# Transformer layers with several attention branches and streamed split weights

A Trainium2 kernel in raw Bass, and a series of changes to it. Each change is traced through the code, then its result is given.

The sync engine streams the weight matrices as chunks through four `raw` slots. For each chunk the Scalar engine makes a high part in `whi` and counts it on `hi_ready`, and the Vector engine makes the remainder in `wlo` and counts it on `lo_ready`. The Tensor engine multiplies both parts with split activations into the four blocks of `acc`, counting `block_done` and `chunk_used`, and the Vector engine evicts the blocks and returns them through `bank_free`. Attention work for the heads is interleaved between the chunks and uses the four blocks of `aux`, ordered by per-step semaphores such as `NA.s["pv"]` and `NA.s["done"]`. Loads are ordered by counts of 16 on semaphores such as `raw_landed` and `h_landed`, and a dependent access on the same engine is ordered by a drain or a semaphore.

## The inputs

The reference program's inputs, by name, type and shape:

~~~text
x: float32 [1, 256, 2048]
meta_tokens: float32 [16, 2048]
mix_norm_g: float32 [1, 2048]
w_in: float32 [1, 2048, 3904]
na_q_g: float32 [1, 128]
na_k_g: float32 [1, 128]
na_rpb: float32 [1, 8, 15, 31]
na_meta_bias: float32 [1, 8, 16]
mla_cq_g: float32 [1, 512]
mla_ckv_g: float32 [1, 256]
w_q_up: float32 [1, 512, 1536]
w_kv_up: float32 [1, 256, 2048]
mla_q_g: float32 [1, 192]
mla_k_g: float32 [1, 192]
na_out_g: float32 [1, 1024]
mla_out_g: float32 [1, 1024]
w_out: float32 [1, 2048, 2048]
ffn_norm_g: float32 [1, 2048]
w_gate: float32 [1, 2048, 5632]
w_up: float32 [1, 2048, 5632]
conv_w: float32 [1, 3, 5632]
conv_b: float32 [1, 5632]
w_down: float32 [1, 5632, 2048]
norm_mix_2: float32 [1, 2048]
norm_ffn_2: float32 [1, 2048]
w_in_2: float32 [1, 2048, 13312]
w_pool_2: float32 [1, 4, 256, 256]
pool_scale_2: float32 [1, 1024]
w_br_a_2: float32 [1, 1024, 2048]
w_br_b_2: float32 [1, 1024, 2048]
w_br_c_2: float32 [1, 1024, 2048]
w_out_2: float32 [1, 2048, 2048]
w_gate_2: float32 [1, 2048, 5632]
w_up_2: float32 [1, 2048, 5632]
w_down_2: float32 [1, 5632, 2048]
rel_bias_2: float32 [8, 32]
norm_final_2: float32 [2048]
~~~

## The kernel

This version passes the check below. Parts that the changes do not touch are left out, as marked.

~~~python
from contextlib import ExitStack
import numpy as np
import concourse.bass as bass
from concourse import mybir
F32 = mybir.dt.float32
F32R = mybir.dt.float32r
ACT = mybir.ActivationFunctionType
ALU = mybir.AluOpType
AX_X = mybir.AxisListType.X
P = 128
D = 2048
DB = D // P
META = 16
SEQ = 256
L = META + SEQ
Q0 = META - 2
NQ = L - Q0
QT = 3
QR = NQ // QT
KR = -(-L // 3)
KR2 = L - 2 * KR
LN_EXP = "natural_log_exp_and_others"
HEADS = 8
EPS = 1e-6
NEG = -1e30
FF = 5632
FFB = FF // P
GRID = 64
ROWS = SEQ // GRID
RPR, RPW = 15, 2 * GRID - 1
ROPE = 64
CQB, CKVB = 4, 2
MLA_QK = 192
WINDOWS = (2, 4, 8, 16)
DISTS = 2 * SEQ - 1
COPIES = 32
BUCKETS = 32
GC = 512
CE = 1024
RING = 4
WARM = 7
AHEAD = 2
CD = DB // 2
CF = FFB // 2
CH = HEADS // 2
VEC_SIZES = dict(mix_g=DB, ffn_g=DB, conv_w=3 * FFB, conv_b=FFB, cq_g=CQB, ckv_g=CKVB, na_q_g=1,
                 na_k_g=1, q_nope_g=1, q_rope_g=1, k_nope_g=1, k_rope_g=1, out_g=DB, mix2_g=DB,
                 ffn2_g=DB, final_g=DB, pool_scale=HEADS)
VEC = {name: sum(list(VEC_SIZES.values())[:i]) for i, name in enumerate(VEC_SIZES)}
NVEC = sum(VEC_SIZES.values())
class At:
    def __init__(self, n=0, g=0):
        self.n, self.g = n, g
    def past(self, chunks, groups):
        return At(self.n + chunks, self.g + groups)
class Turn:
    def __init__(self, at, i, chunks, groups):
        assert chunks % RING == 0
        self.first, self.i, self.chunks, self.groups = at, i, chunks, groups
def chunks_behind(at, j=0):
    return at.n + j if isinstance(at, At) else at.i * at.chunks + (at.first.n + j)
def groups_behind(at, per, j=0):
    return at.g * per + j if isinstance(at, At) else at.i * (at.groups * per) + (at.first.g * per + j)
def shifted(at, chunks, groups):
    if isinstance(at, At):
        return at.past(chunks, groups)
    return Turn(at.first.past(chunks, groups), at.i, at.chunks, at.groups)
def slot_of(at, j):
    return (at.n + j if isinstance(at, At) else at.first.n + j) % RING
def loads_of_slot(at, j):
    if isinstance(at, At):
        return (at.n + j) // RING + 1
    return at.i * (at.chunks // RING) + ((at.first.n + j) // RING + 1)
def build(nc, hT, wts, vecs, ident, ones, tril, triu, cos_sin, rp, meta_b, na_mask, relT, onehot,
          neg, inv_count, out):
    NCH = wts.shape[0]
    dist_dram = nc.dram_tensor("distances", (COPIES, HEADS, DISTS + 1), F32, kind="Internal").ap()
    with ExitStack() as ctx:
        def sb(name, shape, dt=F32):
            return ctx.enter_context(nc.sbuf_tensor(name, shape, dt))
        def sem(name):
            return ctx.enter_context(nc.semaphore(name))
# ... lines 83 to 100 left out
        BIG = 90496
        arena = (nc.sbuf_usable_end - BIG) // 32 * 32
        assert nc.sbuf_base <= arena
        def at(name, offset, shape, dt=F32):
            return nc.alloc_sbuf_tensor_at(name, shape, dt, offset=arena + offset)
# ... lines 106 to 158 left out
        SBN = 3 * P
# ... lines 160 to 169 left out
        ybh = at("ybh", 40960, [P, HEADS, SEQ], F32R)
        ybl = at("ybl", 49152, [P, HEADS, SEQ], F32R)
        msum = at("msum", T0, [P, DB, SEQ])
        mh = at("mh", 0, [P, DB, SEQ], F32R)
        ml = at("ml", T0, [P, DB, SEQ], F32R)
        acc = ctx.enter_context(nc.psum_tensor("acc", [P, 4, 512], F32))
        aux = ctx.enter_context(nc.psum_tensor("aux", [P, 4, 512], F32))
        cos_s, sin_s, kpe, kpe_sq = (tab[:, k, :] for k in range(4))
        kpe_g = quad_b[0:ROPE, 3, :]
        raw_landed = [sem(f"raw_landed{s}") for s in range(RING)]
        hi_ready, lo_ready = sem("hi_ready"), sem("lo_ready")
        chunk_used = sem("chunk_used")
        block_done = sem("block_done")
        bank_free = sem("bank_free")
        vec_landed, consts_landed, eps_ready = sem("vec_landed"), sem("consts_landed"), sem("eps_ready")
        h_landed = [sem(f"h_landed{q}") for q in range(4)]
        warm_ready = sem("warm_ready")
        xh_ready = sem("xh_ready")
        sq_ready, sq_used = sem("sq_ready"), sem("sq_used")
        x_ready = sem("x_ready")
        ss_ready, ss_sum, rs_ready = sem("ss_ready"), sem("ss_sum"), sem("rs_ready")
        lat_hi, lat_ready, lat_sum, lat_rs = sem("lat_hi"), sem("lat_ready"), sem("lat_sum"), sem("lat_rs")
        silu_in, silu_out = sem("silu_in"), sem("silu_out")
        act_hi, act_ready = sem("act_hi"), sem("act_ready")
        bias_landed, bias_masked, bias_free = sem("bias_landed"), sem("bias_masked"), sem("bias_free")
        dist_landed, dist_sum, dist_ready, dist_stored = (
            sem("dist_landed"), sem("dist_sum"), sem("dist_ready"), sem("dist_stored"))
        mask_landed, tables_landed = sem("mask_landed"), sem("tables_landed")
        pool_step, pool_ready = sem("pool_step"), sem("pool_ready")
        yb_hi, gate_out = sem("yb_hi"), sem("gate_out")
        m_sum, m_hi, m_ready = sem("m_sum"), sem("m_hi"), sem("m_ready")
        hg_ready, out_ready, stored = sem("hg_ready"), sem("out_ready"), sem("stored")
        STEPS = ("sqn", "sq", "sqa", "vc", "sums", "rs", "qk", "vtp", "vt", "scores", "sx", "exp", "p", "pt", "ptc", "ptd", "pv", "out", "done")
        S = {k: {s: sem(f"{k}_{s}") for s in STEPS} for k in ("na", "mla", "moba")}
        SB = {s: sem(f"sb_{s}") for s in ("copy", "z", "v", "zs", "ln", "sp", "cum", "u", "exp", "a", "pv", "out", "done")}
# ... lines 205 to 211 left out
        NA = Att("na", QR, QT, L, KR, float(P) ** -0.5, sx_na, pt_na, vt_na, osq_na, small_na, ss_na)
        MLA = Att("mla", QR, QT, L, KR, float(MLA_QK) ** -0.5, sx, pt, vt, osq, small, ss)
        MOBA = Att("moba", P, SEQ // P, SEQ, P, float(P) ** -0.5, sx, pt, vt, osq, small, ss)
        AT_CQ = At()
        AT_CKV = AT_CQ.past(CD, 1)
        AT_QUP = AT_CKV.past(CD, 1)
        AT_KVUP = AT_QUP.past(6, 3)
        AT_QKV = AT_KVUP.past(4, 4)
        AT_OUTB = AT_QKV.past(6 * CD, 6)
        AT_OUTA = AT_OUTB.past(4 * CH, 4)
        AT_FFN = AT_OUTA.past(4 * CH, 4)
        AT_DOWN = AT_FFN.past(11 * 2 * CD, 22)
        AT_IN2 = AT_DOWN.past(4 * CF, 4)
        AT_IN2S = AT_IN2.past(6 * CD, 6)
        AT_MERGEA = AT_IN2S.past(8 * CD, 8)
        AT_POOL = AT_MERGEA.past(4 * (CD + CH), 8)
        AT_MERGE = AT_POOL.past(2, 2)
# ... lines 229 to 231 left out
        AT_END = AT_DOWN2.past(4 * CF, 4)
        assert nc.sbuf_base <= arena
        assert AT_END.n + RING == NCH
        NCONST = 3 * 16
        NA_DMAS = 7
        MOBA_LOADS = 2 * (P // COPIES) * 16
        def flat(ap):
            return ap.rearrange("p e n -> p (e n)")
        block = ctx.enter_context(nc.Block())
        @block.sync
        def _(sp):
            def load(n, slot):
                sp.dma_start(raw[:, slot, :], wts[bass.ds(n, 1)].rearrange("c p f -> p (c f)"))\
                    .then_inc(raw_landed[slot], 16)
            sp.dma_start(vec[:], vecs).then_inc(vec_landed, 16)
            def load_h(q):
                sp.dma_start(h[:, 4 * q:4 * q + 4, :], hT[:, 4 * q:4 * q + 4, :]).then_inc(h_landed[q], 16)
            load_h(0)
            load(0, 0)
            sp.wait_ge(h_landed[0], 16)
            load(1, 1)
            load_h(1)
            load(2, 2)
            sp.wait_ge(h_landed[1], 16)
            load_h(2)
            load(3, 3)
            load_h(3)
            for dst, src in ((ones_s[:], ones), (ident_s[:], ident), (tab[:, 0:2, :], cos_sin)):
                sp.dma_start(dst, src).then_inc(consts_landed, 16)
            with sp.Fori(1, NCH // RING) as i:
                for s in range(RING):
                    sp.wait_ge(lo_ready, i * RING + (s + 1 - RING))
                    load(i * RING + s, s)
            for q in range(4):
                sp.wait_ge(out_ready, q + 1)
                sp.dma_start(out[:, 4 * q:4 * q + 4, :], h[:, 4 * q:4 * q + 4, META:L]).then_inc(stored, 16)
            sp.wait_ge(stored, 64)
        @block.gpsimd
        def _(pool):
            pool.dma_start(onehot_s[:], onehot).then_inc(dist_landed, 16)
            pool.dma_start(neg_s[:], neg).then_inc(dist_landed, 16)
            pool.dma_start(relT_s[:], relT).then_inc(dist_landed, 16)
            pool.dma_start(triu_s[:], triu).then_inc(tables_landed, 16)
            pool.dma_start(invc[:], inv_count).then_inc(tables_landed, 16)
            pool.wait_ge(dist_ready, 1)
# ... lines 277 to 281 left out
            pool.wait_ge(mask_landed, 16)
            with pool.Fori(0, HEADS) as i:
                pool.wait_ge(bias_free, i + 1)
                pool.dma_start(bias[0:QR, :, 0:META], bass.AP(meta_b.tensor, i * META, [[0, QR], [0, 3], [1, META]]))\
# ... lines 286 to 296 left out
                pool.wait_ge(bias_landed, i * (16 * NA_DMAS) + 16 * NA_DMAS)
                pool.tensor_tensor(bias[0:QR], bias[0:QR], mask_s[0:QR], ALU.add).then_inc(bias_masked, 1)
            pool.wait_ge(dist_stored, 16)
            pool.wait_ge(chunk_used, AT_IN2.n + 1)
# ... lines 301 to 312 left out
            def then(ins):
                steps[0] += 1
                ins.then_inc(pool_step, 1)
                pool.wait_ge(pool_step, steps[0])
# ... lines 317 to 333 left out
        def _(act):
            def high_part(at, j):
                j += AHEAD
                act.wait_ge(raw_landed[slot_of(at, j)], loads_of_slot(at, j) * 16)
                if not (isinstance(at, At) and at.n + j < RING):
                    act.wait_ge(chunk_used, chunks_behind(at, j - RING + 1))
                act.activation(whi[:, slot_of(at, j), :], raw[:, slot_of(at, j), :], ACT.Copy).then_inc(hi_ready, 1)
            def high_parts(at, count, first=0):
                for j in range(first, count):
                    high_part(at, j)
            def inv_rms(dst, src, n_features, wait, wait_n, done):
                act.wait_ge(wait, wait_n)
                act.activation(dst, src, ACT.Ln, scale=1.0 / n_features, bias=eps_s[:, 0:1])
                act.drain()
                act.activation(dst, dst, ACT.Exp, scale=-0.5).then_inc(done, 1)
            def residual(at, b0, gain, cols, dst_cols, chunks, first=0, ahead=False):
                high_parts(at, chunks, first)
                if ahead:
# ... lines 352 to 368 left out
            def copy_transposed(a, hd):
                act.wait_ge(a.s["pt"], hd + 1)
                r = a.kt[0][2]
                act.activation(a.pt[0:r, 0:2, 0:a.nq], aux[0:r, 0:2, 0:a.nq], ACT.Copy).then_inc(a.s["ptc"], 1)
            def copy_values_transposed(a):
                act.activation(flat(a.vt[0:KR, 0:2, :]), aux[0:KR, 3, 0:2 * P], ACT.Copy)
                act.activation(a.vt[0:KR2, 2, :], aux[0:KR2, 3, 2 * P:3 * P], ACT.Copy).then_inc(a.s["vt"], 1)
            def outputs(a, hd, dst, gain):
                act.wait_ge(a.s["pv"], hd + 1)
                act.activation(flat(dst[:, bass.ds(hd, 1), 0:NQ]), aux[:, 3, 0:NQ], ACT.Copy,
                               scale=vec[:, bass.ds(hd + gain, 1)])
                act.activation(a.osq[:], aux[:, 3, 0:NQ], ACT.Square).then_inc(a.s["out"], 1)
            def mla_squares(hd):
                act.activation(sq2[:, 0, :], flat(qnope[:, bass.ds(hd, 1), :]), ACT.Square)
                act.activation(sq2[:, 1, :], flat(knope[:, bass.ds(hd, 1), :]), ACT.Square).then_inc(MLA.s["sqn"], 1)
                act.activation(vc[:], flat(vmla[:, bass.ds(hd, 1), :]), ACT.Copy)
            def mla_rope_squares(hd):
                act.activation(sqr[:], flat(qrope[:, bass.ds(hd, 1), :]), ACT.Square)
                act.activation(qg[:], flat(qrope[:, bass.ds(hd, 1), :]), ACT.Copy,
                               scale=vec[0:ROPE, VEC["q_rope_g"]:VEC["q_rope_g"] + 1]).then_inc(MLA.s["sq"], 1)
            def na_squares(hd):
                act.wait_ge(bank_free, 4 + 4 * (AT_QKV.g + 3 * (hd // 4) + 2))
                act.activation(sq2_na[:], qkv[:, 0:2 * HEADS, :].rearrange("p (s e) n -> p s e n", e=HEADS)
                               [:, :, hd, :], ACT.Square).then_inc(NA.s["sq"], 1)
            def na_values(hd):
                act.wait_ge(bank_free, 4 + 4 * (AT_QKV.g + 3 * (hd // 4) + 3))
                act.activation(vc_na[:], qkv[:, 2 * HEADS + hd, :], ACT.Copy).then_inc(NA.s["vc"], 1)
            act.preload_act_table_set(LN_EXP)
            act.wait_ge(vec_landed, 16)
            act.wait_ge(eps_ready, 1)
            for q in range(4):
                act.wait_ge(h_landed[q], 16)
                for b in range(4 * q, 4 * q + 4):
                    act.activation(xh[:, b, :], h[:, b, :], ACT.Copy, scale=vec[:, VEC["mix_g"] + b:VEC["mix_g"] + b + 1])\
                        .then_inc(xh_ready, 1)
                if q == 0:
                    high_part(At(-AHEAD, 0), 0)
                    high_part(At(-AHEAD, 0), 1)
                else:
                    high_part(AT_CQ, 2 * q - 1)
                    act.wait_ge(sq_used, q)
                act.activation(quad_b[:, :, :], h[:, 4 * q:4 * q + 4, :], ACT.Square).then_inc(sq_ready, 1)
                high_part(AT_CQ, 2 * q)
            high_part(AT_CQ, CD - 1)
            inv_rms(rstd[:], aux[:, 3, 0:L], D, ss_sum, 1, rs_ready)
            def latent(at, k0, blocks, gain, c0):
                act.wait_ge(bank_free, groups_behind(at, 4, 4 + 4))
                for k in range(blocks):
                    act.activation(lath[:, k0 + k, c0:L], quad_a[:, k, c0:L], ACT.Copy,
                                   scale=vec[:, gain + k:gain + k + 1])
                return act.activation(quad_b[:, 0:blocks, c0:L], quad_a[:, 0:blocks, c0:L], ACT.Square)
            high_parts(AT_CKV, 2)
            latent(AT_CQ, 0, CQB, VEC["cq_g"], Q0).then_inc(lat_hi, 1)
            high_parts(AT_CKV, 4, 2)
            inv_rms(rs_a[:, Q0:L], aux[:, 3, Q0:L], CQB * P, lat_sum, 1, lat_rs)
            for j in range(4, CD):
                high_part(AT_CKV, j)
            latent(AT_CKV, CQB, CKVB, VEC["ckv_g"], 0)
            act.activation(kpe_g, kpe, ACT.Copy, scale=vec[0:ROPE, VEC["k_rope_g"]:VEC["k_rope_g"] + 1])
# ... lines 428 to 500 left out
            def norm_in_first_group(at, k, done=0):
                high_parts(at, CD - 1, done)
                inv_rms(rstd[:], aux[:, 3, 0:L], D, ss_sum, k, rs_ready)
                high_part(at, CD - 1)
            def ffn(start, turn0, k, before_silu):
                def turn(at, i, first):
                    norm_in_first_group(at, k, 1) if first else high_parts(at, CD)
                    high_parts(shifted(at, CD, 1), before_silu)
# ... lines 509 to 543 left out
            def gate(at):
                act.wait_ge(bank_free, groups_behind(at, 4, 4 + 4))
                act.activation(quad_a[:, :, 0:SEQ], quad_a[:, :, 0:SEQ], ACT.Sigmoid).then_inc(gate_out, 1)
# ... lines 547 to 601 left out
            def times_final_g(b):
                act.activation(h[:, b, META:L], h[:, b, META:L], ACT.Copy,
                               scale=vec[:, VEC["final_g"] + b:VEC["final_g"] + b + 1]).then_inc(hg_ready, 1)
# ... lines 605 to 619 left out
        def _(dve):
            def low_part(at, j):
                j += AHEAD
                dve.wait_ge(hi_ready, chunks_behind(at, j + 1))
                dve.tensor_tensor(wlo[:, slot_of(at, j), :], raw[:, slot_of(at, j), :],
                                  whi[:, slot_of(at, j), :].bitcast(F32), ALU.subtract).then_inc(lo_ready, 1)
            def low_parts(at, count, first=0):
                for j in range(first, count):
                    low_part(at, j)
            def wait_block(at, chunks, ob):
                if ob < 3:
                    dve.wait_ge(block_done, groups_behind(at, 3, ob + 1))
                else:
                    dve.wait_ge(chunk_used, chunks_behind(at, chunks))
            def times_rms(at, chunks, dst, cols, scale=None, rows=P):
                scale = rstd if scale is None else scale
                n = cols.stop - cols.start
                for ob in range(4):
                    wait_block(at, chunks, ob)
                    dve.tensor_tensor(dst(ob), acc[0:rows, ob, 0:n], scale[0:rows, cols], ALU.mult)\
                        .then_inc(bank_free, 1)
            def add_squares(n):
                for ob in range(4):
                    if ob:
                        dve.drain()
                    last = dve.tensor_tensor(ss[:, L - n:L], ss[:, L - n:L], quad_b[:, ob, 0:n], ALU.add)
                return last
            def residual(at, b0, chunks, gain, cols, dst_cols, xh0, sq0, scale=None, first=0, ahead=False):
                low_parts(at, chunks, first)
                n = cols.stop - cols.start
                for ob in range(4):
# ... lines 651 to 656 left out
                    hb = flat(h[:, bass.ds(b0 + ob, 1), cols])
                    dve.tensor_tensor(hb, src, hb, ALU.add).then_inc(bank_free, 1)
                if ahead:
                    low_part(shifted(at, chunks, 1), 0)
# ... lines 661 to 672 left out
            def scaled_scores(a, hd, bias=None, bias_ready=None):
                R, T, K = a.rows, a.tiles, a.keys
                dve.wait_ge(a.s["scores"], hd + 1)
                if bias is None:
                    dve.tensor_reduce(a.small[0:R, 3, 0:T], aux[0:R, 0:T, 0:K], AX_X, ALU.max, negate=True)
                    dve.drain()
                    dve.tensor_scalar(a.small[0:R, 0, 0:T], a.small[0:R, 3, 0:T], a.scale, None, ALU.mult)\
                        .then_inc(a.s["sx"], 1)
                    return
                dve.wait_ge(*bias_ready)
                dve.scalar_tensor_tensor(a.sx[0:R, 0:T, 0:K], aux[0:R, 0:T, 0:K], a.scale, bias[0:R, 0:T, 0:K],
                                         ALU.mult, ALU.add).then_inc(bias_free, 1)
                dve.drain()
                dve.tensor_reduce(a.small[0:R, 0, 0:T], a.sx[0:R, 0:T, 0:K], AX_X, ALU.max, negate=True)\
                    .then_inc(a.s["sx"], 1)
            def probabilities(a, hd):
                R, T, K = a.rows, a.tiles, a.keys
# ... lines 690 to 696 left out
            def copy_transposed(a, hd):
                dve.wait_ge(a.s["pt"], hd + 1)
                dve.tensor_copy(a.pt[0:KR2, 2, 0:a.nq], aux[0:KR2, 2, 0:a.nq]).then_inc(a.s["ptd"], 1)
            def outputs(a, hd, hi, lo, gain):
                dve.wait_ge(a.s["out"], hd + 1)
                dve.scalar_tensor_tensor(flat(lo[:, bass.ds(hd, 1), 0:NQ]), aux[:, 3, 0:NQ], vec[:, bass.ds(hd + gain, 1)],
                                         flat(hi[:, bass.ds(hd, 1), 0:NQ]).bitcast(F32), ALU.mult, ALU.subtract)
                dve.tensor_tensor(a.ss[:, Q0:L], a.ss[:, Q0:L], a.osq[:], ALU.add).then_inc(a.s["done"], 1)
            def rotated(dst, src):
                dve.drain()
# ... lines 707 to 712 left out
            def add_key_rope_squares(hd):
                dve.wait_ge(MLA.s["sqn"], hd + 1)
                dve.tensor_tensor(sq2[0:ROPE, 1, :], sq2[0:ROPE, 1, :], kpe_sq, ALU.add)
            def add_query_rope_squares(hd):
                dve.wait_ge(MLA.s["sq"], hd + 1)
                dve.tensor_tensor(sq2[0:ROPE, 0, :], sq2[0:ROPE, 0, :], sqr[:], ALU.add).then_inc(MLA.s["sqa"], 1)
            def mla_normed(hd):
                dve.wait_ge(MLA.s["rs"], hd + 1)
# ... lines 721 to 726 left out
                dve.tensor_tensor(kr[:], kpe, sq2[0:ROPE, 1, :], ALU.mult)
                dve.drain()
                dve.tensor_tensor(qr[:, 0:NQ], sqr[:, Q0:L], sq2[0:ROPE, 0, Q0:L], ALU.mult)\
                    .then_inc(MLA.s["qk"], 1)
            def na_normed(hd):
                dve.wait_ge(NA.s["rs"], hd + 1)
                dve.scalar_tensor_tensor(qn_na[:, 0:NQ], qkv[:, hd, Q0:L],
                                         vec[:, VEC["na_q_g"]:VEC["na_q_g"] + 1], sq2_na[:, 0, Q0:L], ALU.mult, ALU.mult)
                dve.scalar_tensor_tensor(kn_na[:], qkv[:, HEADS + hd, :],
                                         vec[:, VEC["na_k_g"]:VEC["na_k_g"] + 1], sq2_na[:, 1, :], ALU.mult, ALU.mult)\
                    .then_inc(NA.s["qk"], 1)
            dve.memset(vc[:], 0.0).then_inc(warm_ready, 1)
            dve.memset(eps_s[:], EPS)
            dve.memset(ss[:], 0.0)
            for q in (qnope[:, :, 0:Q0], qrope[:, :, 0:Q0], qkv[:, 0:HEADS, 0:Q0]):
                dve.memset(q, 0.0)
            dve.drain()
            dve.sem_inc(bank_free, 4)
            dve.sem_inc(eps_ready, 1)
            for a in (MLA, NA, MOBA):
                dve.sem_inc(a.s["done"], 1)
            dve.wait_ge(vec_landed, 16)
            for q in range(4):
                for b in range(4 * q, 4 * q + 4):
                    dve.wait_ge(xh_ready, b + 1)
                    last = dve.scalar_tensor_tensor(xl[:, b, :], h[:, b, :],
                                                    vec[:, VEC["mix_g"] + b:VEC["mix_g"] + b + 1],
                                                    xh[:, b, :].bitcast(F32), ALU.mult, ALU.subtract)
                    if b % 2:
                        last.then_inc(x_ready, 1)
                if q == 0:
                    low_part(At(-AHEAD, 0), 0)
                    low_part(At(-AHEAD, 0), 1)
                else:
                    low_part(AT_CQ, 2 * q - 1)
                dve.wait_ge(sq_ready, q + 1)
                add_squares(L).then_inc(sq_used, 1)
                low_part(AT_CQ, 2 * q)
            low_part(AT_CQ, CD - 1)
            dve.wait_ge(rs_ready, 1)
            times_rms(AT_CQ, CD, lambda ob: quad_a[:, ob, Q0:L], slice(Q0, L))
            dve.memset(ss[:], 0.0)
            low_parts(AT_CKV, 2)
            dve.wait_ge(lat_hi, 1)
            for k in range(CQB):
                last = dve.scalar_tensor_tensor(latl[:, k, Q0:L], quad_a[:, k, Q0:L],
                                                vec[:, VEC["cq_g"] + k:VEC["cq_g"] + k + 1],
                                                lath[:, k, Q0:L].bitcast(F32), ALU.mult, ALU.subtract)
            last.then_inc(lat_ready, 1)
            low_parts(AT_CKV, CD, 2)
# ... lines 777 to 808 left out
            dve.wait_ge(dist_sum, 1)
            dve.tensor_tensor(dist, aux[0:HEADS, 0, 0:DISTS + 1], neg_s[:], ALU.add).then_inc(dist_ready, 1)
            dve.memset(ss_na[:], 0.0)
            for j in range(6 * CD):
                hd, step = j // 6, j % 6
                na = hd - 4
                def evict_group():
                    if j % CD == CD - 1:
                        half, part = divmod(j // CD, 3)
                        c0 = 0 if part else Q0
                        times_rms(AT_QKV.past(j - CD + 1, j // CD), CD,
                                  lambda ob: qkv[:, part * HEADS + 4 * half + ob, c0:L], slice(c0, L))
                if step == 0:
# ... lines 822 to 824 left out
                    add_query_rope_squares(hd)
                    low_part(AT_QKV, j)
                    if na >= 0:
                        na_normed(na)
                elif step == 1:
                    rotated(sqr[:], qg[:])
                    low_part(AT_QKV, j)
                    evict_group()
                    mla_normed(hd)
                elif step == 2:
                    if na == 0:
                        dve.wait_ge(dist_stored, 16)
                    if na >= 0:
                        scaled_scores(NA, na, bias, (bias_masked, na + 1))
                    low_part(AT_QKV, j)
                elif step == 3:
                    if na >= 0:
                        probabilities(NA, na)
                    scaled_scores(MLA, hd)
                    low_part(AT_QKV, j)
                    evict_group()
                elif step == 4:
                    if na >= 0:
                        copy_transposed(NA, na)
                    probabilities(MLA, hd)
                    low_part(AT_QKV, j)
                else:
                    copy_transposed(MLA, hd)
                    if na >= 0:
                        outputs(NA, na, mixah, mixal, VEC["out_g"])
                    low_part(AT_QKV, j)
                    evict_group()
            for hd in range(4, HEADS):
                at = AT_OUTB.past((hd - 4) * CH, hd - 4)
                if hd == 4:
                    outputs(MLA, HEADS - 1, mixbh, mixbl, VEC["out_g"] + HEADS)
                    dve.drain()
                    dve.sem_inc(ss_ready, 1)
                else:
                    outputs(NA, hd - 1, mixah, mixal, VEC["out_g"])
                na_normed(hd)
                low_part(at, 0)
                scaled_scores(NA, hd, bias, (bias_masked, hd + 1))
                low_part(at, 1)
                probabilities(NA, hd)
                low_part(at, 2)
                copy_transposed(NA, hd)
                low_part(at, 3)
                if hd == 4:
                    dve.wait_ge(rs_ready, 2)
                    dve.memset(ss[:], 0.0)
                for ob in range(4):
                    wait_block(at, CH, ob)
                    dve.tensor_tensor(oq[:, ob, :], acc[:, ob, 0:NQ], rs_b[:, 0:NQ], ALU.mult).then_inc(bank_free, 1)
                dve.drain()
                hq = h[:, 4 * (hd - 4):4 * (hd - 3), Q0:L]
                dve.tensor_tensor(hq, hq, oq[:], ALU.add)
            outputs(NA, HEADS - 1, mixah, mixal, VEC["out_g"])
            dve.drain()
            dve.sem_inc(ss_ready, 1)
            low_parts(AT_OUTA, 2)
            dve.wait_ge(rs_ready, 3)
            residual(AT_OUTA, 0, CH, "ffn_g", slice(Q0, L), slice(Q0, L), lambda b: DB + b, 5, rs_a, 2, True)
            with dve.Fori(1, 4) as i:
                residual(Turn(AT_OUTA, i, CH, 1), i * 4, CH, "ffn_g", slice(Q0, L), slice(Q0, L),
                         lambda b: i * 4 + (DB + b), i + 5, rs_a, 1, True)
            dve.memset(quad_a[:, :, NQ:NQ + 1], 0.0)
            def ffn(start, turn0, k, conv):
                c0 = Q0 if conv else META
                nt = L - c0
                def turn(at, i, done=0):
                    low_parts(at, CD, done)
                    dve.wait_ge(rs_ready, k)
                    times_rms(at, CD, lambda ob: (quad_a if conv else quad_b)[:, ob, 0:nt], slice(c0, L))
                    dve.drain()
                    if conv:
                        for tap in range(3):
                            low_part(shifted(at, CD, 1), tap)
                            if tap:
                                dve.drain()
                            for ob in range(4):
                                w = vec[:, bass.ds(i * 4 + (VEC["conv_w"] + tap * FFB + ob), 1)]
                                src = quad_a[:, ob, 1 + tap:1 + tap + SEQ]
                                if tap == 0:
                                    last = dve.tensor_scalar(quad_b[:, ob, 0:SEQ], src, w,
                                                             vec[:, bass.ds(i * 4 + (VEC["conv_b"] + ob), 1)],
                                                             ALU.mult, ALU.add)
                                else:
                                    last = dve.scalar_tensor_tensor(quad_b[:, ob, 0:SEQ], src, w, quad_b[:, ob, 0:SEQ],
                                                                    ALU.mult, ALU.add)
                        last.then_inc(silu_in, 1)
                    else:
# ... lines 917 to 961 left out
            def gates(at):
                times_rms(at, CD, lambda ob: quad_a[:, ob, 0:SEQ], slice(META, L))
            def branch(at, i, gate_n, dst):
                dve.wait_ge(gate_out, gate_n)
                for ob in range(4):
                    wait_block(at, CH, ob)
                    dve.tensor_tensor(dst(ob), acc[:, ob, 0:SEQ], quad_a[:, ob, 0:SEQ], ALU.mult).then_inc(bank_free, 1)
            dve.wait_ge(tables_landed, 48)
            with dve.Fori(0, 4) as i:
                start = Turn(AT_MERGEA, i, CD + CH, 2)
                for j in range(CD + CH):
# ... lines 973 to 978 left out
                    if step == 0:
                        dve.wait_ge(SB["z"], hd + 1)
                        dve.tensor_scalar(sbz[:], aux[:, 0, 0:SBN], float(P) ** -0.5, None, ALU.mult).then_inc(SB["zs"], 1)
                    elif step == 1:
                        dve.wait_ge(SB["ln"], hd + 1)
                        dve.scalar_tensor_tensor(sbs[:], sbz[:], 0.0, sbl[:], ALU.max, ALU.add)
                        dve.drain()
                        for c in (0, 2 * P):
                            last = dve.tensor_tensor(sbs[:, c:c + P], sbs[:, c:c + P], triu_s[:], ALU.mult)
                        last.then_inc(SB["sp"], 1)
                        dve.scalar_tensor_tensor(sbz[:], sbz[:], 0.0, sbl[:], ALU.min, ALU.subtract)
                        dve.drain()
# ... lines 991 to 1040 left out
        def _(pe):
            def chunk(at, j, chunks, x_hi, x_lo, n, blocks=4, width=P, row=GC, per_chunk=2, halfway=None):
                slot = slot_of(at, j)
                pe.wait_ge(lo_ready, chunks_behind(at, j + 1))
                for ob in range(blocks):
                    if halfway and ob == 2:
                        halfway()
                    if j == 0:
                        pe.wait_ge(bank_free, groups_behind(at, 4, ob + 1))
                    w = ROPE if blocks < 4 and ob == blocks - 1 else width
                    dst = acc[0:w, ob, 0:n]
                    for t in range(per_chunk):
                        c = t * row + ob * width
                        hi, lo = whi[:, slot, c:c + w], wlo[:, slot, c:c + w]
                        kt = j * per_chunk + t
                        pe.matmul(dst, hi, x_hi(kt), start=kt == 0, stop=False)
                        pe.matmul(dst, hi, x_lo(kt), start=False, stop=False)
                        last = pe.matmul(dst, lo, x_hi(kt), start=False, stop=kt == chunks * per_chunk - 1)
                    if j == chunks - 1 and ob < blocks - 1:
                        last.then_inc(block_done, 1 if ob < blocks - 2 else 5 - blocks)
                last.then_inc(chunk_used, 1)
            def group(at, chunks, *args, waits={}, **kwargs):
                for j in range(chunks):
                    if j in waits:
                        pe.wait_ge(*waits[j])
                    chunk(at, j, chunks, *args, **kwargs)
            def token_sums(wait, n_wait, of=ss):
                pe.wait_ge(wait, n_wait)
                pe.matmul(aux[:, 3, 0:L], ones_s[:], of[:], start=True, stop=True).then_inc(ss_sum, 1)
# ... lines 1070 to 1076 left out
            def transpose_probabilities(a, hd):
                pe.wait_ge(a.s["p"], hd + 1)
                for t in range(a.tiles):
                    for kt, k, nk in a.kt:
                        last = pe.transpose(aux[0:nk, kt, t * a.rows:(t + 1) * a.rows], a.sx[0:a.rows, t, k:k + nk],
                                            ident_s[0:a.rows, 0:a.rows])
                last.then_inc(a.s["pt"], 1)
# ... lines 1084 to 1091 left out
            def transpose_values(src, tiles):
                for kt, k, nk in tiles:
                    last = pe.transpose(aux[0:nk, 3, kt * P:kt * P + P], src[:, k:k + nk], ident_s[:])
                return last
            def x1(t):
                return lambda kt: t[:, kt, :]
            def x2(t):
                return lambda kt: t[:, kt, 0:SEQ]
            def xq(t):
                return lambda kt: t[:, kt, 0:NQ]
            def xtail(t):
                return lambda kt: t[:, kt, Q0:L]
            def first_chunk(x_hi, x_lo, n):
                pe.wait_ge(hi_ready, 1)
                for ob in range(4):
                    pe.wait_ge(bank_free, ob + 1)
                    for t in range(2):
                        c = t * GC + ob * P
                        pe.matmul(acc[:, ob, 0:n], whi[:, 0, c:c + P], x_hi(t), start=t == 0, stop=False)
                        pe.matmul(acc[:, ob, 0:n], whi[:, 0, c:c + P], x_lo(t), start=False, stop=False)
                pe.wait_ge(lo_ready, 1)
                for ob in range(4):
                    for t in range(2):
# ... lines 1115 to 1164 left out
            def na_sums(hd):
                pe.wait_ge(NA.s["sq"], hd + 1)
                for s in range(2):
                    last = pe.matmul(aux[:, s, 0:L], ones_s[:], sq2_na[:, s, :], start=True, stop=True)
                last.then_inc(NA.s["sums"], 1)
            def na_scores(hd):
                pe.wait_ge(NA.s["qk"], hd + 1)
                for t in range(QT):
                    last = pe.matmul(aux[0:QR, t, 0:L], qn_na[:, t * QR:(t + 1) * QR], kn_na[:], start=True, stop=True)
                last.then_inc(NA.s["scores"], 1)
            def na_values(hd):
                pe.wait_ge(NA.s["vc"], hd + 1)
                pe.wait_ge(NA.s["done"], hd + 1)
                transpose_values(vc_na, NA.kt).then_inc(NA.s["vtp"], 1)
            for j in range(6 * CD):
# ... lines 1180 to 1185 left out
                if step == 0:
                    if na >= 0:
                        pe.wait_ge(NA.s["rs"], na + 1)
                    mla_sums(hd)
                elif step == 1 and na >= 0:
                    pe.wait_ge(MLA.s["rs"], hd + 1)
                    na_scores(na)
                    pe.wait_ge(MLA.s["vt"], hd + 1)
                    na_values(na)
                elif step == 2:
                    if na >= 0:
                        pe.wait_ge(NA.s["sx"], na + 1)
                    mla_scores(hd)
                elif step == 3 and na >= 0:
                    pe.wait_ge(MLA.s["exp"], hd + 1)
                    transpose_probabilities(NA, na)
                elif step == 4:
                    if na >= 0:
                        weigh_values(NA, na)
                    transpose_probabilities(MLA, hd)
                elif step == 5:
                    if na >= 0:
                        pe.wait_ge(NA.s["done"], na + 2)
                    weigh_values(MLA, hd)
                    if na >= -1:
                        na_sums(na + 1)
            for hd in range(4, HEADS):
                at = AT_OUTB.past((hd - 4) * CH, hd - 4)
                def finish_head():
                    weigh_values(NA, hd)
                    if hd + 1 < HEADS:
                        na_sums(hd + 1)
                for j in range(CH):
                    chunk(at, j, CH, xq(mixbh), xq(mixbl), NQ, halfway=finish_head if j == 3 else None)
                    if j == 0:
                        na_scores(hd)
                        pe.wait_ge(MLA.s["done"], HEADS + 1)
                    elif j == 1 and hd == 4:
                        token_sums(ss_ready, 1)
                    elif j == 2:
                        pe.wait_ge(rs_ready, 2)
                        na_values(hd)
                        transpose_probabilities(NA, hd)
            for j in range(CH):
                pe.wait_ge(NA.s["done"], 2 * j + 3)
                if j == 2:
                    token_sums(ss_ready, 2, ss_na)
                chunk(AT_OUTA, j, CH, xq(mixah), xq(mixal), NQ)
            with pe.Fori(1, 4) as i:
                group(Turn(AT_OUTA, i, CH, 1), CH, xq(mixah), xq(mixal), NQ)
            def ffn(start, c0, c1, n, x0):
                def turn(at, first):
                    xs = (lambda kt: xh[:, kt, c0:c0 + n], lambda kt: xl[:, kt, c0:c0 + n], n)
                    norm_in_first_group(at, *xs, x0) if first else group(at, CD, *xs)
                    group(shifted(at, CD, 1), CD, lambda kt: xh[:, kt, c1:c1 + SEQ], lambda kt: xl[:, kt, c1:c1 + SEQ],
                          SEQ)
                turn(start, True)
                with pe.Fori(1, 11) as i:
                    turn(Turn(start, i, 2 * CD, 2), False)
            def down(start, a0):
                for k in range(4):
                    group(start.past(k * CF, k), CF, x1(acth), x1(actl), SEQ,
                          waits={0: (act_ready, a0 + 10), CF - 2: (act_ready, a0 + 11)} if k == 0 else {})
            ffn(AT_FFN, Q0, META, NQ, 8)
            down(AT_DOWN, 0)
            norm_in_first_group(AT_IN2, x2(xh), x2(xl), SEQ, 12)
            with pe.Fori(1, 6) as i:
                group(Turn(AT_IN2, i, CD, 1), CD, x2(xh), x2(xl), SEQ)
            with pe.Fori(0, HEADS) as i:
                at = Turn(AT_IN2S, i, CD, 1)
                for j in range(CD):
                    chunk(at, j, CD, x2(xh), x2(xl), SEQ)
                    if j == 0:
                        pe.wait_ge(MOBA.s["qk"], i + 1)
# ... lines 1260 to 1269 left out
            with pe.Fori(0, 4) as i:
                start = Turn(AT_MERGEA, i, CD + CH, 2)
                for j in range(CD + CH):
# ... lines 1273 to 1286 left out
                    elif step == 3:
                        pe.wait_ge(SB["sp"], hd + 1)
                        pe.matmul(aux[:, 2, 0:SEQ], tril_s[:], sbs[:, 0:SEQ], start=True, stop=False)
                        pe.matmul(aux[:, 2, P:SEQ], ones_s[:], sbs[:, SEQ:SBN], start=False, stop=True)
# ... lines 1291 to 1299 left out
            for g in range(2):
                at = AT_POOL.past(g, g)
                slot = slot_of(at, 0)
                pe.wait_ge(lo_ready, at.n + 1)
                for ob in range(4):
                    pe.wait_ge(bank_free, 4 * at.g + ob + 1)
# ... lines 1306 to 1331 left out
def _blocks(a, n):
    return np.ascontiguousarray(np.asarray(a).reshape(n, P).T)
def _chunks(w, c0, c1, rows=2, width=GC):
    part = w[:, c0:c1]
    if c1 - c0 < width:
        part = np.concatenate([part, np.zeros((w.shape[0], width - (c1 - c0)), w.dtype)], axis=1)
    n = w.shape[0] // (rows * P)
    return part.reshape(n, rows, P, width).transpose(0, 2, 1, 3).reshape(n, P, rows * width)
def _layout(inputs):
# ... lines 1341 to 1343 left out
    stream = []
    def groups(w, lo=0, hi=None):
        for c in range(lo, w.shape[1] if hi is None else hi, GC):
            stream.append(_chunks(w, c, c + GC))
# ... lines 1348 to 1387 left out
    def column(a, n=P):
        c = np.zeros((P, 1), np.float32)
        c[:n, 0] = a
        return c
# ... lines 1392 to 1411 left out
def _constants():
# ... lines 1413 to 1422 left out
    mask[2:, META:] = np.where(np.tile(seen, (ROWS, ROWS)), 0.0, NEG)
# ... lines 1424 to 1438 left out
_ARGS = ("hT", "wts", "vecs", "ident", "ones", "tril", "triu", "cos_sin", "rp", "meta_b", "na_mask", "relT",
         "onehot", "neg", "inv_count")
def kernel(**inputs):
# ... lines 1442 to 1446 left out
    for name in _ARGS:
        a = np.ascontiguousarray(given[name])
        arrays[f"in_{name}"] = a
        args.append(nc.dram_tensor(f"in_{name}", a.shape, F32, kind="ExternalInput").ap())
    out = nc.dram_tensor("out_T", (P, DB, SEQ), F32, kind="ExternalOutput").ap()
# ... lines 1452 to 1456 left out
~~~

## The check

Each version is built for the chip and then run in the instruction-level simulator with its race detector on. The run must end, and the outputs must be finite and agree with the reference within bounds. A version can fail by a data race (a PSUM bank conflict among them), a semaphore race, a deadlock, NaN or inf, wrong values, a read of memory that it has not written, or a refusal by the build. The simulator fills memory that was never written with NaN and refuses most reads of bytes that still belong to an earlier tile.

## Change 1, to the kernel above

~~~diff
--- before.py
+++ after.py
@@ -251,14 +251,24 @@
             sp.wait_ge(h_landed[0], 16)
             load(1, 1)
             load_h(1)
+            sp.wait_ge(raw_landed[0], 16)
             load(2, 2)
+            load(3, 3)
             sp.wait_ge(h_landed[1], 16)
             load_h(2)
-            load(3, 3)
+            sp.wait_ge(lo_ready, 1)
+            load(4, 0)
+            sp.wait_ge(h_landed[2], 16)
             load_h(3)
+            sp.wait_ge(lo_ready, 2)
+            load(5, 1)
+            sp.wait_ge(lo_ready, 3)
+            load(6, 2)
             for dst, src in ((ones_s[:], ones), (ident_s[:], ident), (tab[:, 0:2, :], cos_sin)):
                 sp.dma_start(dst, src).then_inc(consts_landed, 16)
-            with sp.Fori(1, NCH // RING) as i:
+            sp.wait_ge(lo_ready, 4)
+            load(7, 3)
+            with sp.Fori(2, NCH // RING) as i:
                 for s in range(RING):
                     sp.wait_ge(lo_ready, i * RING + (s + 1 - RING))
                     load(i * RING + s, s)
~~~

The sync engine reorders its first loads and issues chunks 4 to 7 by hand, so its loop starts at 2. Two things are to be checked: whether each wait on `lo_ready` covers the last read of the `raw` slot being refilled, and whether every such count can be reached with only the `h` quarters, chunks and constants issued before it.

A `raw` slot is read twice: `high_part` reads it and raises `hi_ready`, then `low_part` waits for that count, reads it again and raises `lo_ready`. A `lo_ready` of n + 1 therefore covers both reads of chunk n. Chunks 4, 5, 6 and 7 go to slots 0, 1, 2 and 3 behind `lo_ready` at 1, 2, 3 and 4, the counts of chunks 0 to 3 in those slots. The loop then begins at i = 2 with chunk 8 behind 5, so no chunk is loaded twice.

Before the wait for 1, `h` quarters 0 to 2 and chunks 0 to 3 are issued, and the waits passed on the way are on loads only. Counts 1 to 3 come from the Vector engine's q = 0 turn, which needs `xh_ready` to 4, `hi_ready` to 3 and `sq_ready` at 1, all from quarter 0 and chunks 0 to 2. Count 4 needs quarter 1 and chunk 3. `high_part` skips `chunk_used` while `at.n + j < RING`, so none of the four depends on the Tensor engine, the constants or quarter 3. Each wait is reached.

Verdict: it passes the check.

Result: the version passed the check.

## Change 2, on top of change 1

~~~diff
--- before.py
+++ after.py
@@ -244,10 +244,12 @@
                 sp.dma_start(raw[:, slot, :], wts[bass.ds(n, 1)].rearrange("c p f -> p (c f)"))\
                     .then_inc(raw_landed[slot], 16)
             sp.dma_start(vec[:], vecs).then_inc(vec_landed, 16)
-            def load_h(q):
-                sp.dma_start(h[:, 4 * q:4 * q + 4, :], hT[:, 4 * q:4 * q + 4, :]).then_inc(h_landed[q], 16)
-            load_h(0)
+            def load_h(q, first=0, count=4):
+                b = 4 * q + first
+                sp.dma_start(h[:, b:b + count, :], hT[:, b:b + count, :]).then_inc(h_landed[q], 16)
+            load_h(0, 0, 2)
             load(0, 0)
+            load_h(0, 2, 2)
             sp.wait_ge(h_landed[0], 16)
             load(1, 1)
             load_h(1)
@@ -409,10 +411,12 @@
             for q in range(4):
                 act.wait_ge(h_landed[q], 16)
                 for b in range(4 * q, 4 * q + 4):
+                    if b == 2:
+                        high_part(At(-AHEAD, 0), 0)
+                        act.wait_ge(h_landed[0], 32)
                     act.activation(xh[:, b, :], h[:, b, :], ACT.Copy, scale=vec[:, VEC["mix_g"] + b:VEC["mix_g"] + b + 1])\
                         .then_inc(xh_ready, 1)
                 if q == 0:
-                    high_part(At(-AHEAD, 0), 0)
                     high_part(At(-AHEAD, 0), 1)
                 else:
                     high_part(AT_CQ, 2 * q - 1)
@@ -764,8 +768,9 @@
                                                     xh[:, b, :].bitcast(F32), ALU.mult, ALU.subtract)
                     if b % 2:
                         last.then_inc(x_ready, 1)
+                    if b == 1:
+                        low_part(At(-AHEAD, 0), 0)
                 if q == 0:
-                    low_part(At(-AHEAD, 0), 0)
                     low_part(At(-AHEAD, 0), 1)
                 else:
                     low_part(AT_CQ, 2 * q - 1)
~~~

The first quarter of `h` is loaded as two halves counted on `h_landed[0]`, and the first chunk's high and low parts move between the halves. Two things are to be checked: whether `h_landed[0]` at 16 proves that blocks 0 and 1 have landed, and whether the earlier `low_part` waits only for a `hi_ready` increment that the Scalar engine can reach.

`load_h(0, 0, 2)` and `load_h(0, 2, 2)` both end in `.then_inc(h_landed[q], 16)` with q = 0. The sync engine issues them with only `load(0, 0)` between and no wait, so both can be in flight when it reaches `sp.wait_ge(h_landed[0], 16)`. The Trainium skill's "DMA: Bandwidth & Descriptors" states that completion is not in issue order and that each DMA engine posts its own +1. A count of 16 can therefore be the first half, the second half, or some increments of each.

That wait then has two possible causes, which is a semaphore race. The Scalar engine's `act.wait_ge(h_landed[q], 16)` rests on the same value and goes on to read blocks 0 and 1 of `h`, so a chip can hand it bytes that have not landed. The later wait for 32 is sound, because it needs both loads in full.

For the earlier `low_part`, `hi_ready` at 1 comes from `high_part(At(-AHEAD, 0), 0)` in front of block 2. That call waits only for `raw_landed[0]` at 16 and needs no Vector work, so this place is in order. The shared count decides.

Verdict: it fails with a semaphore race.

Result: the version failed with a semaphore race.

~~~text
SemaphoreRace: SP (I-115) waits for semaphore $112 h_landed0 >= 16, which can be met by SP (I-111) (incremented it to 16) and also by SP (I-113) (incremented it to 32): on hardware the wait may pass after either.
~~~

## Change 3, on top of change 1

~~~diff
--- before.py
+++ after.py
@@ -182,6 +182,7 @@
         block_done = sem("block_done")
         bank_free = sem("bank_free")
         vec_landed, consts_landed, eps_ready = sem("vec_landed"), sem("consts_landed"), sem("eps_ready")
+        h_half_landed = sem("h_half_landed")
         h_landed = [sem(f"h_landed{q}") for q in range(4)]
         warm_ready = sem("warm_ready")
         xh_ready = sem("xh_ready")
@@ -244,10 +245,12 @@
                 sp.dma_start(raw[:, slot, :], wts[bass.ds(n, 1)].rearrange("c p f -> p (c f)"))\
                     .then_inc(raw_landed[slot], 16)
             sp.dma_start(vec[:], vecs).then_inc(vec_landed, 16)
-            def load_h(q):
-                sp.dma_start(h[:, 4 * q:4 * q + 4, :], hT[:, 4 * q:4 * q + 4, :]).then_inc(h_landed[q], 16)
-            load_h(0)
+            def load_h(q, first=0, count=4, landed=None):
+                b = 4 * q + first
+                sp.dma_start(h[:, b:b + count, :], hT[:, b:b + count, :]).then_inc(landed or h_landed[q], 16)
+            load_h(0, 0, 2)
             load(0, 0)
+            load_h(0, 2, 2, h_half_landed)
             sp.wait_ge(h_landed[0], 16)
             load(1, 1)
             load_h(1)
@@ -409,10 +412,12 @@
             for q in range(4):
                 act.wait_ge(h_landed[q], 16)
                 for b in range(4 * q, 4 * q + 4):
+                    if b == 2:
+                        high_part(At(-AHEAD, 0), 0)
+                        act.wait_ge(h_half_landed, 16)
                     act.activation(xh[:, b, :], h[:, b, :], ACT.Copy, scale=vec[:, VEC["mix_g"] + b:VEC["mix_g"] + b + 1])\
                         .then_inc(xh_ready, 1)
                 if q == 0:
-                    high_part(At(-AHEAD, 0), 0)
                     high_part(At(-AHEAD, 0), 1)
                 else:
                     high_part(AT_CQ, 2 * q - 1)
~~~

The first quarter of `h` is loaded as two halves, the second counted on the new `h_half_landed`, and the first chunk's high part moves between them. Two things are to be checked: whether every read of blocks 2 and 3 of `h` is ordered behind `h_half_landed`, and whether the moved `high_part` keeps `hi_ready` at one increment per chunk, in chunk order.

`load_h(0, 0, 2)` counts on `h_landed[0]` and `load_h(0, 2, 2, h_half_landed)` on its own semaphore, one DMA of 16 each, so 16 on either means that all of that half has landed. The Scalar engine passes `act.wait_ge(h_half_landed, 16)` at b = 2, before `xh` of blocks 2 and 3 and before the `Square` over `h[:, 4 * q:4 * q + 4, :]` with q = 0. The Vector engine reads `h[:, b, :]` for blocks 2 and 3 behind `xh_ready` at 3 and 4, which the Scalar engine raises after that wait. Every read of the second half in this turn is behind its load.

The condition `b == 2` is true once, in quarter 0, and the call after block 3 is removed. Chunk 0 therefore raises `hi_ready` to 1 at block 2, chunk 1 to 2 after block 3, and `high_part(AT_CQ, 2 * q)` with q = 0 takes chunk 2 to 3. The moved call waits for `raw_landed[0]` at 16, and `load(0, 0)` is issued before the sync engine's first wait. Nothing in that path needs the Vector engine's later work, so `low_part` still finds its counts in order.

Verdict: it passes the check.

Result: the version passed the check.

## Change 4, on top of change 3

~~~diff
--- before.py
+++ after.py
@@ -254,24 +254,14 @@
             sp.wait_ge(h_landed[0], 16)
             load(1, 1)
             load_h(1)
-            sp.wait_ge(raw_landed[0], 16)
             load(2, 2)
-            load(3, 3)
             sp.wait_ge(h_landed[1], 16)
             load_h(2)
-            sp.wait_ge(lo_ready, 1)
-            load(4, 0)
-            sp.wait_ge(h_landed[2], 16)
+            load(3, 3)
             load_h(3)
-            sp.wait_ge(lo_ready, 2)
-            load(5, 1)
-            sp.wait_ge(lo_ready, 3)
-            load(6, 2)
             for dst, src in ((ones_s[:], ones), (ident_s[:], ident), (tab[:, 0:2, :], cos_sin)):
                 sp.dma_start(dst, src).then_inc(consts_landed, 16)
-            sp.wait_ge(lo_ready, 4)
-            load(7, 3)
-            with sp.Fori(2, NCH // RING) as i:
+            with sp.Fori(1, NCH // RING) as i:
                 for s in range(RING):
                     sp.wait_ge(lo_ready, i * RING + (s + 1 - RING))
                     load(i * RING + s, s)
@@ -769,8 +759,9 @@
                                                     xh[:, b, :].bitcast(F32), ALU.mult, ALU.subtract)
                     if b % 2:
                         last.then_inc(x_ready, 1)
+                    if b == 1:
+                        low_part(At(-AHEAD, 0), 0)
                 if q == 0:
-                    low_part(At(-AHEAD, 0), 0)
                     low_part(At(-AHEAD, 0), 1)
                 else:
                     low_part(AT_CQ, 2 * q - 1)
~~~

The sync engine's load order returns to four chunks ahead of a loop from 1, and the Vector engine makes the first chunk's low part after block 1. Two things are to be checked: whether the loop loads each later chunk once and only after its `raw` slot is read, and whether `low_part` there waits on a `hi_ready` count reachable without later Vector work.

Chunks 0 to 3 are loaded by hand into slots 0 to 3, and `sp.Fori(1, NCH // RING)` starts with chunk 4, so the hand loads and the loop do not overlap. Before `load(i * RING + s, s)` the loop waits for `lo_ready` at `i * RING + (s + 1 - RING)`, which is 1 for chunk 4 and 2 for chunk 5. That count says `low_part` of the chunk four earlier, in the same slot, has finished. That `low_part` itself waited for `hi_ready` of its chunk, so the Scalar engine's read of the slot is also done.

The Vector engine's `low_part(At(-AHEAD, 0), 0)` at b = 1 waits for `hi_ready` at 1. In this version the Scalar engine raises it at block 2, after `xh` of blocks 0 and 1, behind `h_landed[0]`, `raw_landed[0]` and the start-up counts `vec_landed` and `eps_ready`. The Vector engine gave `eps_ready` before its loop, and chunk 0 needs no `chunk_used`. Then `xh_ready` at 3 follows from `h_half_landed`. The old call after block 3 is gone, so `lo_ready` rises once for chunk 0 and next for chunk 1.

Verdict: it passes the check.

Result: the version passed the check.

## Change 5, to the kernel above

~~~diff
--- before.py
+++ after.py
@@ -854,15 +854,20 @@
                         outputs(NA, na, mixah, mixal, VEC["out_g"])
                     low_part(AT_QKV, j)
                     evict_group()
+            def add_to_h(hd):
+                dve.drain()
+                hq = h[:, 4 * (hd - 4):4 * (hd - 3), Q0:L]
+                dve.tensor_tensor(hq, hq, oq[:], ALU.add)
             for hd in range(4, HEADS):
                 at = AT_OUTB.past((hd - 4) * CH, hd - 4)
                 if hd == 4:
                     outputs(MLA, HEADS - 1, mixbh, mixbl, VEC["out_g"] + HEADS)
                     dve.drain()
                     dve.sem_inc(ss_ready, 1)
-                else:
+                na_normed(hd)
+                if hd > 4:
                     outputs(NA, hd - 1, mixah, mixal, VEC["out_g"])
-                na_normed(hd)
+                    add_to_h(hd - 1)
                 low_part(at, 0)
                 scaled_scores(NA, hd, bias, (bias_masked, hd + 1))
                 low_part(at, 1)
@@ -876,10 +881,8 @@
                 for ob in range(4):
                     wait_block(at, CH, ob)
                     dve.tensor_tensor(oq[:, ob, :], acc[:, ob, 0:NQ], rs_b[:, 0:NQ], ALU.mult).then_inc(bank_free, 1)
-                dve.drain()
-                hq = h[:, 4 * (hd - 4):4 * (hd - 3), Q0:L]
-                dve.tensor_tensor(hq, hq, oq[:], ALU.add)
             outputs(NA, HEADS - 1, mixah, mixal, VEC["out_g"])
+            add_to_h(HEADS - 1)
             dve.drain()
             dve.sem_inc(ss_ready, 1)
             low_parts(AT_OUTA, 2)
~~~

The drain and the addition of `oq` to `h` move into `add_to_h`, called after the next head's `na_normed` and the previous head's `outputs`, and once after the loop. Two things are to be checked: whether each `oq` is added before the next head overwrites it, and whether `na_normed` ahead of `outputs` leaves no cycle among the waits on `NA.s`.

Iteration hd ends with four writes of `oq`, and iteration hd + 1 calls `add_to_h(hd)`, which begins with `dve.drain()`, so the writes are complete when it reads them. The next writes of `oq` stand at the end of that iteration, behind `scaled_scores` with a bias, which holds a drain of its own. Heads 4, 5 and 6 are added in iterations 5, 6 and 7 and head 7 after the loop, to blocks 0–3, 4–7, 8–11 and 12–15 of `h`. Each `oq` is added once before it is overwritten.

`na_normed(hd)` waits for `NA.s["rs"]` at hd + 1 and `outputs(NA, hd - 1, ...)` for `NA.s["out"]` at hd. Both follow from `finish_head` of head hd - 1, which issues `weigh_values(NA, hd - 1)` and `na_sums(hd)`. The Tensor engine asks for the resulting `NA.s["done"]`, hd + 1 with the starting credit of 1, in `na_values(hd)`, after chunk 2 of head hd. In between it needs `bank_free` from the earlier `oq` writes, `NA.s["qk"]` from `na_normed(hd)`, now ahead of `outputs`, and for chunk 2 the `lo_ready` of `low_part(at, 0)`, which stands behind `outputs` and `add_to_h` but needs nothing beyond `finish_head` of head hd - 1 for them. No wait points back.

Verdict: it passes the check.

Result: the version passed the check.

## Change 6, on top of change 5

~~~diff
--- before.py
+++ after.py
@@ -1219,7 +1219,7 @@
                     if hd + 1 < HEADS:
                         na_sums(hd + 1)
                 for j in range(CH):
-                    chunk(at, j, CH, xq(mixbh), xq(mixbl), NQ, halfway=finish_head if j == 3 else None)
+                    chunk(at, j, CH, xq(mixbh), xq(mixbl), NQ)
                     if j == 0:
                         na_scores(hd)
                         pe.wait_ge(MLA.s["done"], HEADS + 1)
@@ -1229,6 +1229,8 @@
                         pe.wait_ge(rs_ready, 2)
                         na_values(hd)
                         transpose_probabilities(NA, hd)
+                    elif j == 3:
+                        finish_head()
             for j in range(CH):
                 pe.wait_ge(NA.s["done"], 2 * j + 3)
                 if j == 2:
~~~

The Tensor engine now calls `finish_head` after the whole fourth chunk of each head instead of halfway through it. Two things are to be checked: whether the later `weigh_values` and `na_sums` leave no cycle with the waits of the Scalar and Vector engines, and whether the `aux` banks they write have been read by every earlier consumer.

`chunk` with j = 3 has one wait, `pe.wait_ge(lo_ready, ...)` at its top, because `bank_free` is asked only when j = 0. Between the old and the new place of the call lie the 12 matmuls of blocks 2 and 3, none of which waits. Their `block_done` and `chunk_used` increments now come before `finish_head`, and the Vector engine's `oq` writes of those two blocks wait for them. It then waits in `na_normed(hd + 1)` for counts that `finish_head` leads to. The Tensor engine asks for the `bank_free` of those writes in the next head's chunk 0, after `finish_head`, so no circle closes.

The 12 matmuls write `acc`, not `aux`. The Tensor engine's `aux` sequence stays `na_scores`, in head 4 `token_sums`, then `na_values`, `transpose_probabilities`, `weigh_values`, `na_sums`, and every wait in front of each of these is still in front of it. The next write of banks 0 and 1, `na_scores(hd + 1)`, is behind `NA.s["qk"]`, raised by `na_normed(hd + 1)` after `NA.s["rs"]`. The next write of bank 3, `na_values(hd + 1)`, is behind `NA.s["done"]` at hd + 2, raised after both `outputs` functions have read that bank.

Verdict: it passes the check.

Result: the version passed the check.
